# A change to a kernel

A Trainium2 kernel in Tile. Each change is traced through the code before it is run; then its result is given, and at the end why.

## The inputs

From the reference program:

~~~python
D_MODEL = 1024
BATCH = 1
SEQ = 1024
DEPTH = 2
CTX_LEN = 256
GRID_W = 64
N_MIXERS = 3
MIXER_POOL = 0
MIXER_ATTN = 1
MIXER_RET = 2
POOL_WINDOWS = (2, 4, 8, 16)
POOL_GROUP = D_MODEL // 4
ATTN_HEADS = 8
ATTN_KV_HEADS = 2
ATTN_HEAD_DIM = D_MODEL // ATTN_HEADS
ATTN_GROUP = ATTN_HEADS // ATTN_KV_HEADS
Q_BLOCK = 128
ROPE_THETA = 10000.0
RET_HEADS = 4
RET_DK = D_MODEL // RET_HEADS
RET_DV = 2 * D_MODEL // RET_HEADS
RET_CHUNK = 128
D_FF = 2816
CONV_WIDTH = 3
EPS = 1e-6
kernel_name = 'hybrid_pool_gqa_retention_convffn_dit'
_drawn_inputs = setup_inputs
def setup_inputs(seed: int = 0) -> dict:
    key = jax.random.key(seed)
    ks = jax.random.split(key, 22)
    n_pool, n_attn, n_ret = _layer_counts()
    d = D_MODEL
    def nrm(k, shape):
        return jax.random.normal(k, shape, jnp.float32)
    def w(k, shape, fan_in, gain=1.0):
        return nrm(k, shape) * (gain * fan_in ** -0.5)
    def ones_noise(k, shape):
        return 1.0 + 0.05 * nrm(k, shape)
    decay_base = jnp.asarray(np.log(2.0 ** (5 + np.arange(RET_HEADS)) - 1.0).astype(np.float32))
    return {
        'x': nrm(ks[0], (BATCH, SEQ, d)),
        'c': nrm(ks[1], (BATCH, d)),
        'ctx': nrm(ks[2], (BATCH, CTX_LEN, d)),
        'c_ctx': nrm(ks[3], (d,)),
        'ada_w': w(ks[4], (DEPTH, d, 6 * d), d, 0.5),
        'ada_b': 0.01 * nrm(ks[5], (DEPTH, 6 * d)),
        'norm_w': ones_noise(ks[6], (DEPTH, 2, d)),
        'pool_w': w(ks[7], (n_pool, 4, POOL_GROUP, POOL_GROUP), POOL_GROUP),
        'pool_b': 0.01 * nrm(ks[8], (n_pool, d)),
        'pool_scale': ones_noise(ks[9], (n_pool, d)),
        'attn_w_qkv': w(ks[10], (n_attn, d, (ATTN_HEADS + 2 * ATTN_KV_HEADS) * ATTN_HEAD_DIM), d),
        'attn_q_gain': ones_noise(ks[11], (n_attn, ATTN_HEAD_DIM)),
        'attn_k_gain': ones_noise(ks[12], (n_attn, ATTN_HEAD_DIM)),
        'attn_w_o': w(ks[13], (n_attn, ATTN_HEADS * ATTN_HEAD_DIM, d), ATTN_HEADS * ATTN_HEAD_DIM),
        'ret_w_in': w(ks[14], (n_ret, d, 2 * RET_HEADS * RET_DK + 2 * RET_HEADS * RET_DV), d),
        'ret_decay_logit': decay_base[None, None, :] + 0.1 * nrm(ks[15], (n_ret, 2, RET_HEADS)),
        'ret_gn_w': ones_noise(ks[16], (n_ret, RET_HEADS * RET_DV)),
        'ret_w_out': w(ks[17], (n_ret, RET_HEADS * RET_DV, d), RET_HEADS * RET_DV),
        'ffn_w_up': w(ks[18], (DEPTH, d, 2 * D_FF), d),
        'ffn_conv_w': w(ks[19], (DEPTH, CONV_WIDTH, 2 * D_FF), CONV_WIDTH),
        'ffn_conv_b': 0.01 * nrm(ks[20], (DEPTH, 2 * D_FF)),
        'ffn_w_down': w(ks[21], (DEPTH, D_FF, d), D_FF),
    }
def setup_inputs(seed=0):
    import zlib
    import numpy as np
    out = dict(_drawn_inputs(seed))
    spreads = {}
    factors = {'ctx': 8.0,
     'c_ctx': 3.441,
     'ada_b': 3.839,
     'pool_b': 8.0,
     'pool_scale': 3.914,
     'attn_q_gain': 8.0,
     'attn_k_gain': 8.0,
     'ffn_conv_b': 8.0}
    for name, (base, spread) in spreads.items():
        noise = np.random.default_rng([zlib.crc32(name.encode()), seed]).standard_normal(out[name].shape)
        drawn = base * np.exp(spread * noise) if base else spread * noise
        out[name] = __import__('jax').numpy.asarray(drawn.astype(out[name].dtype))
    for name, factor in factors.items():
        out[name] = (out[name] * factor).astype(out[name].dtype)
    return out
~~~

## The kernel

This version passes the check below. Parts that the changes do not touch are left out, as marked.

~~~python
from contextlib import ExitStack
import numpy as np
import concourse.bass as bass
import concourse.tile as tile
from concourse import mybir
from concourse.masks import make_identity
from concourse._compat import with_exitstack
F32 = mybir.dt.float32
F32R = mybir.dt.float32r
AF = mybir.ActivationFunctionType
ALU = mybir.AluOpType
AX = mybir.AxisListType
# ... lines 13 to 17 left out
LAT = 1024
CTX = 256
TOK = LAT + CTX
NT = TOK // P
NLT = LAT // P
# ... lines 23 to 25 left out
KVH = 2
HD = 128
# ... lines 28 to 33 left out
TM = 176
# ... lines 35 to 47 left out
def _band_table():
# ... lines 49 to 51 left out
    for g, w in enumerate(WINDOWS):
# ... lines 53 to 64 left out
def backbone(ctx: ExitStack, tc: tile.TileContext, io, out: bass.AP):
# ... lines 66 to 113 left out
    tm_lat, tm_ctx = at(TM, NLT, D), at(TM + 4 * NLT, NT - NLT, D)
    def tm(i, *cut):
        v = tm_lat[:, i] if i < NLT else tm_ctx[:, i - NLT]
        return v[:, cut[0] : cut[1]] if cut else v
    def tm_pair(i):
        return tm_lat[:, i : i + 2] if i < NLT else tm_ctx
# ... lines 120 to 125 left out
    def split(hi, lo, src, lo_eng=None):
        nc.scalar.copy(hi, src)
        (lo_eng or nc.gpsimd).tensor_tensor(out=lo, in0=src, in1=hi.bitcast(F32), op=ALU.subtract)
# ... lines 129 to 152 left out
    scaled = [at(112 + 2.125 * (3 + i), BAND) for i in range(NT)]
# ... lines 154 to 163 left out
    for i in range(NT):
        src = x_in[i * P : (i + 1) * P] if i < NLT else ctx_in[(i - NLT) * P : (i - NLT + 1) * P]
        nc.sync.dma_start(tm(i), src)
# ... lines 167 to 208 left out
    def rows_in(src, a, b):
        pt, n = one(), b - a
        nc.tensor.transpose(pt[:, 0:n], src[0:n], ident[0:n, 0:n])
# ... lines 212 to 224 left out
    def to_row(src, n, r, ps, stg):
        nc.tensor.transpose(ps[0 : n * KT, 0:P], src, ident)
# ... lines 227 to 257 left out
    ss, mm_, rs, tt_ = (st[:, q, 0:NT] for q in range(4))
# ... lines 259 to 266 left out
    def make_bands():
        o = 0
        for v in (1, 2):
            eng = nc.vector if v == 1 else nc.gpsimd
            eng.tensor_copy(bands[v], bands[0])
            for g, w in enumerate(WINDOWS):
# ... lines 273 to 277 left out
    def scale_band(i):
        v = 1 if i in (0, NLT) else 2 if i in (NLT - 1, NT - 1) else 0
        nc.vector.tensor_scalar(out=scaled[i], in0=bands[v], scalar1=rs[:, i : i + 1], scalar2=1.0,
                                op0=ALU.mult, op1=ALU.mult)
    def window(kt, o, n):
# ... lines 283 to 294 left out
        for q, (i, a, b, sh) in enumerate(parts):
# ... lines 296 to 298 left out
        split(hi, lo, ps[:, 0:n], nc.vector)
# ... lines 300 to 317 left out
    def mix(i):
        s = int(i >= NLT)
# ... lines 320 to 326 left out
    def mix_out(i, eng):
        y = ys()
        nc.vector.tensor_tensor(out=y, in0=mixps.pop(i), in1=mixrow[int(i >= NLT)], op=ALU.mult)
        eng.tensor_tensor(out=tm(i), in0=tm(i), in1=y, op=ALU.add)
    zs = at(152, KT, 32)
    def shift_a():
        nc.gpsimd.memset(zs, 0.0)
        for s in range(2):
            sh = mod[:, 0, 0, s]
            for g, w in enumerate(WINDOWS):
# ... lines 337 to 352 left out
    def add_bias(i, eng):
        eng.tensor_tensor(out=tm(i), in0=tm(i), in1=brow[int(i >= NLT)], op=ALU.add)
# ... lines 355 to 377 left out
    for i in range(NT):
# ... lines 379 to 381 left out
    on(20.5, lambda: rstd_of(5, NT))
    for i in range(NT):
# ... lines 384 to 391 left out
    for q, u in enumerate(units0[:5]):
# ... lines 393 to 409 left out
    for n, i in enumerate((0, 1, 8, 9, 2, 3, 4, 5, 6, 7)):
# ... lines 411 to 414 left out
    for n, i in enumerate((8, 9, 0, 1, 2, 3, 4, 5, 6, 7)):
# ... lines 416 to 433 left out
        acts = sorted(acts, key=lambda a: a[0])
# ... lines 435 to 460 left out
    place = {(j, op): slots[4 * j + n] for j in range(2) for n, op in enumerate(PLAIN)}
    place.update({(j, op): slots[(8 * (j - 1) + n) % 12] for j in range(2, NJ) for n, op in enumerate(OPS)})
# ... lines 463 to 472 left out
    def w0_make(j, op):
# ... lines 474 to 477 left out
        src = {"a11": a11, "a12": a12, "a21": a21, "a22": a22, "s1": sfa, "s2": sfb, "s3": sfa, "s4": sfb}[op]
# ... lines 479 to 485 left out
        split(*place[j, op], src)
# ... lines 487 to 514 left out
    def conv_ops(l, j, half, dst, src, n):
        cv, f = conv[l], half * NJ + j
        def ident():
            nc.scalar.activation(dst, src, AF.Identity, scale=cv[:, 1, f : f + 1], bias=cv[:, 3, f : f + 1])
        def tap(t):
            d = t - 1
            lo, hi = max(0, -d), min(n, n - d)
            nc.vector.scalar_tensor_tensor(out=dst[:, lo:hi], in0=src[:, lo + d : hi + d], scalar=cv[:, t, f : f + 1],
# ... lines 523 to 614 left out
    def put(items, j=None, p=None, every=0, also=()):
        also = list(also)
        t0 = span(pe)
        for n, item in enumerate(items):
# ... lines 619 to 652 left out
    acts = [(1, lambda: rstd_of(4, NLT))] + [(2, lambda i=i: norm2(i, i > 5)) for i in range(4, NLT)]
    acts += [(t_man, lambda: ctx.enter_context(tc.manual_schedule()))]
    acts += [(t_lat + 0.01 * q, lambda q=q: t0_subs(q)) for q in range(HK)]
    acts += [(t_lat + 2 + n, lambda m=m: t0_hi(m)) for n, m in enumerate((1, 0, 2, 3))]
    acts += [(t_lat + 6 + n, lambda m=m: t0_lo(m)) for n, m in enumerate((1, 0, 2, 3))]
    for j, t in ((0, end0), (1, end1)):
        acts += ctx_acts(j, end[j, "Gb"], end[j, "Vb"]) + lat_acts(j, t - 0.7 + 1.3 * j, t - 0.7, t + 4 + 6 * j, 3.8 + 4.5 * j)
    acts += [(t_raw + 0.1 * n, lambda op=op: w0_make(1, op)) for n, op in enumerate(PLAIN)]
    t_made = 0
    for j in range(2, NJ):
        if j < last:
            acts.append((max(t_made, use[j, "a11"][0] - 9) + 0.01, lambda j=j: w0_load(j + 1)))
        for n, op in enumerate(OPS):
# ... lines 666 to 697 left out
    def d0_split(n):
        if n < len(seq0):
            w, u = dw_raw.pop(n), dg_raw.pop(n)
            ws, gs = wd0(), tuple(x[:, 0 : u.shape[1]] for x in g0_sp())
            split(*gs, u, nc.vector)
            split(*ws, w)
# ... lines 704 to 721 left out
    def d0_out(i, half):
        c = half * 512
        v = tm(i, c, c + 512)
        nc.vector.tensor_tensor(out=v, in0=bank(BANKS0[i][half]), in1=g2rows[int(i >= NLT)][:, c : c + 512], op=ALU.mult)
# ... lines 726 to 755 left out
    def ada_reduce(u):
# ... lines 757 to 760 left out
        def add_up():
            ps = small()[:, 0:256]
            for s, acc in enumerate(av):
# ... lines 764 to 788 left out
    vlat, vc = at(TM + 32, NLT, KVH * HD), at(156, NT - NLT, KVH * HD)
# ... lines 790 to 796 left out
    def wq_split(cg, q, eng=None):
        hi, lo = (w[:, 2 * q : 2 * q + 2] for w in wq[cg])
        split(hi, lo, wraws.pop((cg, q)), eng)
    def stream(i):
        return int(i >= NLT)
# ... lines 802 to 820 left out
    def turn_tile(i, l, sub, xh, f, hi, lo, banks, on_act=False):
        for hf in range(2):
            turn_half(i, l, sub, hf, xh, f, banks(), on_act)
        split(hi, lo, f.rearrange("p (k t) -> p k t", k=KT))
    def prep_a(i):
        if i < NLT:
# ... lines 827 to 832 left out
    def prep_b(i, hf, pt, on_act=False):
        turn_half(i, 1, 0, hf, xh_, xf_, pt, on_act)
        if hf:
            split(*h1s[i % 2], xf_.rearrange("p (k t) -> p k t", k=KT), None if i else nc.vector)
# ... lines 837 to 839 left out
    def project(i, cg, bank_=None):
# ... lines 841 to 848 left out
        def evac():
            if cg < 2:
                nc.scalar.copy(qk[:, 4 * cg : 4 * cg + 4].rearrange("p h d -> p (h d)"), ps[0])
            else:
                nc.scalar.copy(qk[:, HEADS:NH].rearrange("p h d -> p (h d)"), ps[0][:, 0:256])
                nc.scalar.copy(vlat[:, i] if i < NLT else vc[:, i - NLT], ps[0][:, 256:512])
        return [(T3, lambda k=k: mm(k)) for k in range(KT)] + [(0, evac)]
    def shape_qk(i, which, part):
        lat = i < NLT
        h0, h1 = (0, HEADS) if which == "q" else (HEADS, NH)
        nh = h1 - h0
        qk = qks[i % 2]
        qv, tmp = qk[:, h0:h1], (qtmp7 if i == NLT - 1 and which == "q" else qtmp)[:, h0:h1]
        h_ = hs[:, :, 2 * (i % 2) + (which == "q"), 0:nh]
        if part == 0:
            nc.scalar.activation(tmp, qv, AF.Square)
            nc.vector.tensor_reduce(out=h_[:, 0], in_=tmp, axis=AX.X, op=ALU.add)
            rstd_a(h_[:, 0], HD, h_[:, 2])
            return
        if part == 1:
            rstd_b(h_[:, 0], HD, *(h_[:, q] for q in range(1, 4)))
            (nc.gpsimd if i == NLT - 1 and which == "q" else nc.vector).tensor_tensor(out=qv, in0=qv, in1=h_[:, 2, :, None].broadcast_to([P, nh, HD]), op=ALU.mult)
        eng = nc.gpsimd if which == "q" else nc.vector
        if part == 1:
            eng.tensor_tensor(out=qv, in0=qv, in1=gain[:, int(which == "k"), None].broadcast_to([P, nh, HD]),
                              op=ALU.mult)
            return
        for op in rope_ops(i, which) if lat else ():
            op()
    def rope_ops(i, which):
        late = i == NLT - 1 and which == "q"
        dve = nc.gpsimd if i >= NLT - 2 and which == "q" else nc.vector
# ... lines 881 to 903 left out
    def turn_k(i, pt=None):
# ... lines 905 to 908 left out
        split(kth[:, :, i * P : (i + 1) * P], ktl[:, :, i * P : (i + 1) * P], kv_, nc.vector)
    nc.vector.tensor_scalar(out=gain[:, 0], in0=gain[:, 0], scalar1=HD ** -0.5, scalar2=None, op0=ALU.mult)
    def shape_acts(i, which, *times):
        return [(t, lambda p=p: shape_qk(i, which, p)) for p, t in enumerate(times[: 3 if i < NLT else 2])]
    base = span(pe)
# ... lines 914 to 920 left out
    acts += [(base + 0.3, lambda: row_in(g2rows[1], 1)), (base + 0.2, lambda: row_in(g2rows[0], 0))]
    acts += [(base + 8 + q, lambda q=q: ada_load(q)) for q in range(2)]
    outs0 = [i for tiles in GROUPS0 for i in tiles]
    acts += [(base + 60 + n, lambda i=i: x0_get(i)) for n, i in enumerate(outs0[:2])]
    ada_ops = {u: [op for n, e in enumerate(ada_list) if e[0] == u for op in ada_op(n)] for u in range(6)}
    starts = {}
    def out_acts(i, t):
        n = outs0.index(i)
        r = [(t + 0.05 + 0.01 * half, lambda half=half: d0_out(i, half)) for half in range(2)]
        return r + ([(t + 0.08, lambda: x0_get(outs0[n + 2]))] if n + 2 < NT else [])
    t23 = Ring((bank(2), bank(3)))
    tp = Ring(bank(b) for b in (5, 6, 7))
    for g, tiles in enumerate(GROUPS0):
# ... lines 934 to 955 left out
        for a, i in enumerate(tiles):
# ... lines 957 to 963 left out
    acts += [(ta + 8 + 4.5 * n, op) for n, op in enumerate(op for u in range(3) for op in ada_ops[u])]
    acts += [(tb + 3, lambda: setattr(small, "items", [bank(4), bank(5)]))]
    acts += [(tc_ + 3, lambda: setattr(small, "items", [bank(2), bank(3)]))]
    for u, t in enumerate((tb + 12, tb + 60, tc_ + 10)):
        acts += [(t + 9 * n, fn) for n, fn in enumerate(ada_reduce(u))]
# ... lines 969 to 972 left out
    acts += [(tail + 1 + 0.1 * q, lambda q=q: wq_load(0, q)) for q in range(4)]
    acts += [(tail + 7 + 4 * q, lambda q=q: (wq_split(0, q), wq_load(1, q))) for q in range(4)]
    base = span(pe)
    acts += [(base + 0.5 + 1.5 * q, lambda q=q: wq_split(1, q, nc.vector if q % 2 else None)) for q in range(4)]
    acts += shape_acts(8, "k", tail + 13, tail + 15.5, 0) + [(base - 3, lambda: rope_in(0))]
    acts += shape_acts(9, "k", base + 0.3, base + 2, 0)
    for i in range(NLT - 1):
        body = project(i, 2)
        if i > 1:
            body += [(0.9, lambda i=i: turn_q(i - 2, tp))]
        if i == 0:
            body.insert(5, (0.2, lambda: turn_k(8)))
        if i == 1:
            body.insert(5, (0.2, lambda: turn_k(0)))
        body += prep_items(i + 1, tp) + project(i, 0)
        if i == 0:
            body += [(0.2, lambda: turn_k(9))]
        body += project(i, 1)
        acts += [(base + 16, lambda i=i: rope_in(i + 1))]
        acts += shape_acts(i, "k", base + (7.5 if i else 5.45), base + 9.5, base + 10)
        if i + 2 < NLT:
            acts += [(base + 7.2, lambda i=i: prep_a(i + 2)), (base + 10.5, lambda i=i: prep_s(i + 2))]
        end = base + span(body)
        acts += shape_acts(i, "q", *(end + 0.1, end + 1.5, end + (13 if i < NLT - 2 else 14)))
        if i:
            body += [(0.2, lambda i=i: turn_k(i))]
        pe += body
        base += span(body)
    NHG = HEADS // KVH
    NU = NLT * KVH
    vh, vl = hl(0, NT, KVH * HD)
    probs = [at(o, TOK) for o in (20, 25, 148, 104, 153, 96, TM + 32, 137, 142)]
    qsp = [(at(30, NHG, P, r=True), at(109, NHG, P, r=True)), (at(TM + 37, NHG, P, r=True), at(101, NHG, P, r=True))]
    qsp1 = hl(32, NHG, P)
    pts = Ring(hl(o, 512) for o in (160, 164, 168, 172))
    ptb = Ring(bank(b) for b in (5, 6))
    woh, wol = hl(32, KT, D)
    woraw = Ring([at(132, D)])
    def q_split(u):
        i, kv = divmod(u, KVH)
        qh, ql = qsp1 if u == 1 else qsp[u % 2]
        split(qh, ql, tm(i, kv * 512, (kv + 1) * 512).rearrange("p (h t) -> p h t", h=NHG))
    def score(u, h):
        i, kv = divmod(u, KVH)
        qh, ql = qsp1 if u == 1 else qsp[u % 2]
        par = h % 2
        parts = ((0, 512), (512, 512), (1024, 256)) if par == 0 else ((256, 512), (768, 512), (0, 256))
        for o, n in parts:
            mm3(psum[:, par * TOK + o : par * TOK + o + n], qh[:, h], ql[:, h],
                kth[:, kv, o : o + n], ktl[:, kv, o : o + n], True, True)
    def soft_max(u, h):
        par = h % 2
        pb, s_ = probs[(4 * u + h) % len(probs)], stt[:, 4 * (u % 2) + h]
        nc.vector.tensor_scalar(out=pb, in0=psum[:, par * TOK : (par + 1) * TOK], scalar1=-1.0, scalar2=None,
                                op0=ALU.mult, op1=ALU.min, accum_out=s_[:, 0:1])
    def soft_exp(u, h):
        pb, s_ = probs[(4 * u + h) % len(probs)], stt[:, 4 * (u % 2) + h]
        nc.scalar.activation(pb, pb, AF.Exp, scale=-1.0, bias=s_[:, 0:1], accum_out=s_[:, 1:2])
    def soft_div(u, h):
        pb, s_ = probs[(4 * u + h) % len(probs)], stt[:, 4 * (u % 2) + h]
        nc.vector.reciprocal(s_[:, 2:3], s_[:, 1:2])
        nc.gpsimd.tensor_scalar(out=pb, in0=pb, scalar1=s_[:, 2:3], scalar2=1.0, op0=ALU.mult, op1=ALU.mult)
    turned = {}
    def turn_p(n):
        u, k = divmod(n, NT)
        pt = ptb()
        for h in range(NHG):
            nc.tensor.transpose(pt[:, h * P : (h + 1) * P], probs[(4 * u + h) % len(probs)][:, k * P : (k + 1) * P], ident)
        turned[n] = pts()
        split(*turned[n], pt, nc.vector)
    def pv(n):
        u, k = divmod(n, NT)
        i, kv = divmod(u, KVH)
        ph, pl = turned.pop(n)
        mm3(bank(7), vh[:, k, kv * HD : (kv + 1) * HD], vl[:, k, kv * HD : (kv + 1) * HD], ph, pl, k == 0, k == NT - 1)
        if k == NT - 1:
            nc.scalar.copy(tm(i, kv * 512, (kv + 1) * 512), bank(7))
    wos = {}
    def wo_load(k):
        wos[k] = woraw()
# ... lines 1053 to 1060 stand in the diff
    p70, p71 = project(i7, 0), project(i7, 1, bank(7))
    pe += project(i7, 2) + [(0.9, lambda: turn_q(i7 - 2, ptb))] + p70 + p71[:5] + [(0.2, lambda: turn_k(i7, ptb()))] + p71[5:]
    ahead = [(0, h) for h in range(NHG)] + [(1, 0), (1, 1)]
    for n, e in enumerate(ahead):
        t = span(pe) + TS
        pe += [(TS, lambda e=e: score(*e))]
        acts += [(t - 0.1, lambda e=e: soft_max(*e))]
# ... lines 1068 to 1075 stand in the diff
    grow, g2r, xr = at(104, D), at(128, D), at(148, D)
    def out_split(i):
        split(*osp[i % 2], tm(i).rearrange("p (h t) -> p h t", h=KT))
    def xr_load(i):
        nc.sync.dma_start(xr, x2_d[i * P : (i + 1) * P])
    def out_begin():
        row_in(grow, 2)
        out_split(0)
        xr_load(0)
        nc.scalar.activation(st[:, 3, 0:1], eps, AF.Sqrt)
    heads = {7: 1, 0: 2, 2: 3, 5: 0}
    NTOT = NU * NT
    small.items = ptb.items
    for q in range(2):
        ada_load(ADA0 + q)
    def ada_add(n):
        nc.gpsimd.tensor_tensor(out=accs[4], in0=accs[4], in1=ada_row1(n), op=ALU.add)
        if n + 2 < len(ada_list):
            ada_load(n + 2)
    extra = {}
    slots = [n for n in range(NT, NTOT) if n % NT in (4, 8)]
    for n, t in zip(range(ADA0, len(ada_list)), slots):
        u, k = ada_list[n]
        extra.setdefault(t, []).append(ada_ops[u][k])
        if k:
            extra.setdefault(t + 1, []).append(lambda n=n: ada_add(n))
        sums = ada_reduce(u) if k == KT - 1 else ()
        for m, fn in enumerate(sums):
            extra.setdefault(t + 5 + 5 * m, []).append(fn)
    wo_at = {2: 0, 4: 1, 6: 2, 8: 3, 10: 4, 13: 5, 14: 6, 15: 7}
    pend = [ahead[5]]
    side = {n: lambda i=i, hf=hf: turn_q(i, ptb, (hf,)) for n, i, hf in ((1, i7 - 1, 0), (3, i7 - 1, 1), (16, i7, 0), (19, i7, 1))}
    side[NTOT - NT] = out_begin
    side.update(zip((4, 6, 7, 9, 11, 13), [lambda: shape_qk(i7, "q", 1)] + rope_ops(i7, "q")))
    for n in range(NTOT):
        u, k = divmod(n, NT)
        if n + LOOK < NTOT:
            turn_p(n + LOOK)
        new = []
        if k in heads:
            h = heads[k]
            us = u + (2 if h < 2 else 1)
            if us < NU:
                score(us, h)
                new.append((us, h))
        pv(n)
        for e in pend:
            soft_exp(*e)
        divs, pend = pend, []
        for e in new:
            soft_max(*e)
        for e in divs:
            soft_div(*e)
        pend = new
        if k == 0 and u + 2 < NU:
            q_split(u + 2)
        if n in side:
            side[n]()
        for fn in extra.get(n, ()):
            fn()
        if u in wo_at and k == 1:
            wo_load(wo_at[u])
        if u in wo_at and k == 6:
            wo_split(wo_at[u])
    h3 = {0: (at(112, KT, 512, r=True), at(0, KT, 512, r=True)), 512: (at(16, KT, 512, r=True), at(152, KT, 512, r=True))}
    xh_ = at(132, D)
    mmb = Ring(bank(b) for b in (0, 1, 2, 3))
    tp = Ring(bank(b) for b in (4, 5, 6, 7))
    def out_half(i, half):
        oh, ol = osp[i % 2]
        ps = mmb()
        c = half * 512
        for k in range(KT):
            mm3(ps, oh[:, k], ol[:, k], woh[:, k, c : c + 512], wol[:, k, c : c + 512], k == 0, k == KT - 1)
        v = tm(i, c, c + 512)
        nc.vector.tensor_tensor(out=v, in0=ps, in1=grow[:, c : c + 512], op=ALU.mult)
        nc.vector.tensor_tensor(out=v, in0=v, in1=xr[:, c : c + 512], op=ALU.add)
    late_lo = []
    def turn3(i):
        f = tm(i)
# ... lines 1156 to 1158 left out
        if i == NLT - 2:
# ... lines 1160 to 1162 left out
        else:
            split(hi, lo, f.rearrange("p (k t) -> p k t", k=KT), nc.vector if i == NLT - 1 else None)
# ... lines 1165 to 1203 left out
    def w_split(j, which):
        if which == 5:
            split(*gate_of(j), wraw[j, 0])
        else:
            split(*sums_of(j)[which], sf_of(j)[which] if which < 4 else wraw[j, 1][:, HK:])
# ... lines 1209 to 1227 left out
    def up_acts(j, end):
# ... lines 1229 to 1231 left out
        def ident(half):
            f = half * NJ + j
            src = psum[:, b[1] * 512 : (b[1] + 2) * 512] if half == 0 else psum[:, 4 * 512 : 6 * 512]
            nc.scalar.activation(cs1[half], src, AF.Identity, scale=cv[:, 1, f : f + 1], bias=cv[:, 3, f : f + 1])
# ... lines 1236 to 1281 left out
    for i in range(NLT):
        if i + 1 < NLT:
# ... lines 1284 to 1288 left out
        if i + 1 < NLT:
# ... lines 1290 to 1292 left out
        if i == NLT - 1:
# ... lines 1294 to 1297 left out
        if i == NLT - 2:
            split(*value_early, wraw[0, 1])
# ... lines 1300 to 1307 left out
    pe.insert(10, (0.9, lambda: turn3(NLT - 1)))
# ... lines 1309 to 1319 left out
    acts = [(2, lambda: w_split(1, 1)), (4, lambda: t_op(0, 0, nc.vector)), (8, lambda: w_split(1, 2))]
    acts += [(8.1 + 0.1 * m, lambda m=m: t_op(m, 0, nc.vector)) for m in (1, 2, 3)]
    acts += [(9 + 0.1 * m, lambda m=m: t_op(m, 1, nc.vector)) for m in range(4)]
    acts += [(14 + 0.1 * n, lambda m=m, q=q: t_hi(m, q)) for n, (m, q) in enumerate(((1, 0), (0, 0), (1, 1), (0, 1)))]
    acts += [(18.5, lambda: t_lo(1, nc.vector)), (18.6, lambda: t_lo(0, nc.vector))]
    acts += [(18.7, lambda: w_split(1, 3)), (18.8, lambda: w_split(1, 0)), (18.9, lambda: w_load(2)), (20, lambda: w_split(1, 4)), (20.1, lambda: w_split(2, 5))]
    acts += [(19 + 0.1 * n, lambda m=m, q=q: t_hi(m, q)) for n, (m, q) in enumerate(((2, 0), (2, 1), (3, 0), (3, 1)))]
# ... lines 1327 to 1329 left out
    for j in range(2, NJ):
# ... lines 1331 to 1333 left out
        for q, which in enumerate((5, 1, 0, 2, 3, 4)):
# ... lines 1335 to 1355 left out
    def dn_split(n):
        if n < len(seq):
            w, u = dn_raw.pop(n)
            ws, gs = wd_sp(), tuple(x[:, 0 : u.shape[1]] for x in g_sp())
            split(*gs, u, nc.vector)
            split(*ws, w)
# ... lines 1362 to 1378 left out
    base = span(pe)
# ... lines 1380 to 1383 left out
    acts += [(base - 1, lambda: dn_split(2)), (base - 0.9, lambda: dn_load(6)), (base - 3, lambda: row_in(g2r, 3))]
    t = base
    AHEAD = 3
    for g, tiles in enumerate(GROUPS):
# ... lines 1388 to 1403 left out
        for a, i in enumerate(tiles):
# ... lines 1405 to 1431 left out
~~~

## The check

Each version is built for the chip and then run in the instruction-level simulator with its race detector on. The run must end, and the outputs must be finite and agree with the reference within bounds. A version can fail by a data race, a semaphore race, a deadlock, NaN or inf, wrong values, a read of memory that it has not written, or a refusal by the build. The simulator fills memory that was never written with NaN and refuses most reads of bytes that still belong to an earlier tile. Tile gives a tile its slot at its first write; tiles of one tag take their slots in the order in which the code first writes them, while other ready work may be reordered; a deadlock over slots is found when the kernel is built. The race detector takes semaphore waits and drains, with what follows from them, as order. Queue order serves between TensorE's matmuls and transposes, except in the row-tile case below; on another engine it does not order a compute instruction's write after an earlier compute instruction's read, whatever the distance. It also counts as data races, when nothing orders them, two engines on one PSUM bank and 32-partition quadrant, reads included; two matmuls from different row tiles of one tiling mode into one bank and quadrant; and two Pool instructions in which different Q7 cores both read or both write the same 16 partitions, the cores being counted from each operand's start partition. A wait on an engine's compute instruction covers its earlier compute instructions. Most reads of SBUF or PSUM bytes last written under another tensor's name are refused, padding included.

## Change 1, to the kernel above

~~~diff
--- before.py
+++ after.py
@@ -1053,8 +1053,8 @@
         nc.sync.dma_start(wos[k], io["attn_w_o"][0, k * P : (k + 1) * P])
     def wo_split(k):
         split(woh[:, k], wol[:, k], wos.pop(k))
-    def v_split(a, b, src):
-        split(vh[:, a:b], vl[:, a:b], src, nc.vector)
+    def v_split(k):
+        split(vh[:, k : k + 2], vl[:, k : k + 2], vlat[:, k : k + 2] if k < NLT else vc)
     LOOK = 3
     TS, TT = 2.5 * T3, 0.44
     i7 = NLT - 1
@@ -1068,8 +1068,8 @@
         if n < 5:
             acts += [(t, lambda e=e: soft_exp(*e)), (t + 2.4, lambda e=e: soft_div(*e))]
     acts += shape_acts(i7, "k", base + 5.3, base + 6.5, base + 7)
-    acts += [(base + 6, lambda: q_split(0)), (base + 11.5, lambda: q_split(1)), (base + 19.5, lambda: v_split(0, NLT, vlat)),
-             (base + 22, lambda: v_split(NLT, NT, vc)), (base + 22.1, lambda: shape_qk(i7, "q", 0))]
+    acts += [(base + 6, lambda: q_split(0)), (base + 11.5, lambda: q_split(1)), (base + 16.7, lambda: shape_qk(i7, "q", 0))]
+    acts += [(base + 18.5 + 1.6 * q, lambda k=k: v_split(k)) for q, k in enumerate((8, 0, 2, 4, 6))]
     pe += [(TT, lambda n=n: turn_p(n)) for n in range(LOOK)]
     play(pe, acts)
     osp = [hl(96, KT, P), hl(140, KT, P)]
~~~

### Trace

1. The hunks, in order.
   - `v_split(a, b, src)` becomes `v_split(k)`. It takes two planes of `vh`, `vl` per call, with source `vlat[:, k:k+2]` or `vc`. The subtract moves from VectorE to the GpSimd default of `split`.
   - The two calls at base+19.5 (planes 0..7) and base+22 (planes 8, 9) become five at base+18.5, 20.1, 21.7, 23.3 and 24.9, for k = 8, 0, 2, 4, 6.
   - `shape_qk(i7, "q", 0)` moves from base+22.1 to base+16.7. It touches `qks[1]`, `qtmp7` and `hs`.

2. Shapes and coverage. k=8 gives `vh[:, 8:10]`, [128, 2, 256], against `vc`, `at(156, NT - NLT, KVH * HD)`, of the same shape. k=0, 2, 4, 6 cover planes 0..7 from `vlat`. All ten planes are written once, and `lambda k=k` binds each index. Closed.

3. Engine legality. `nc.scalar.copy(hi, src)` and `nc.gpsimd.tensor_tensor` touch only SBUF, since `vlat`, `vc`, `vh` and `vl` are all `at`/`hl` views. The bar on GpSimd and PSUM is not met. Every operand spans the same 128 partitions, so each Pool core stays in its own 16. The Trainium skill (GPSIMD engine) calls for a wait only where a Pool read crosses to partitions another core wrote; here the hi half comes from ScalarE, through a tracked dependency. Closed.

4. Are V sources overwritten before a later split? In KiB, `vlat` is 208..216, plane k at 208+k; `vc` is 156..158. `probs` entries take 5 KiB each. `probs[4]` is 153..158 and covers `vc`. `probs[6]` is 208..213 and covers `vlat` planes 0..4. `qsp[1]` starts at 213 and covers planes 5 and 6.

5. Who writes these, and when? `T3` is in omitted lines. The passing act at base+5.45 for i=0 must follow 8*T3+0.2, so T3 should be below about 0.656; three 512-column streams suggest about 0.64. The projections end at base + 24*T3 + 1.1, about base+16.5. The score for `ahead[4]` = (1, 0) ends 12.5*T3 later, near base+24.5. Its `soft_max` writes `probs[4]` near 24.4, and `vc` was split at 18.5. Doing k=8 first closes this.

6. `probs[6]` belongs to (1, 2), which is scored in the main loop at n=0 after `play(pe, acts)` has issued everything, the split at 24.9 included. `qsp[1]` is first written by `q_split(3)` at n=10, since u=1 uses `qsp1`. A GpSimd read followed by a VectorE or ScalarE write is a cross-engine dependency, which Tile waits for. Closed.

7. Destinations. `vh` is 0..10 and `vl` 10..20. If former projection weights lie there, the last projection matmul is issued by about base+16.5, or 16.7 at T3=0.65. The first split, at 18.5, is later in either case. `probs[0]` starts at 20, and `qsp[0]` and `qsp1` start at 30 and 32. No overlap.

8. Does every V read follow the splits? `pv(0)` reads `vh[:, 0]` in the main loop, after `play`. `turn_p(0..2)` does not read V. A split at 24.9 queued behind `soft_div` on GpSimd costs time, not order. Closed.

9. The moved square. Part 0 runs `nc.scalar.activation(tmp, qv, AF.Square)` over heads 0..7 of `qks[1]`. Heads 4..7 come from `nc.scalar.copy(qk[:, 4 * cg : 4 * cg + 4]...)`, the zero-length `evac` item ending `p71`. Does base+16.7 follow it? The items before it sum to 24*T3 + 0.9 + 0.2: 16.46 at T3=0.64, 16.70 at 0.65, 16.8 at 0.655. At 0.64 the square follows by 0.24. At 0.65 it is a tie decided by the omitted `play`; issued early, it would square tile 5's heads and give wrong norms. The constants 5.3 (against 8*T3) and 11.5 (against 16*T3+0.9) leave margins of 0.18 and 0.36 at 0.64, so 16.7 fits that pattern. The deciding `T3` line is left out, so this stays a modest risk.

10. `qtmp7` and `hs`. The address of `qtmp7` is left out. Its part 0 content is reduced at once into `h_[:, 0]`, in slot 2*1+1=3, while the "k" work of tile 7 uses slot 2. Part 1 of tile 7's q stays at n=4, so the statistic need only survive as before; tile 5's q part 1 ended a body earlier. Whether `qtmp7` covers bytes live between 16.7 and 22.1 cannot be settled from printed lines. V sources are unlikely, because those bytes become `probs[6]` and `probs[4]` around the time the late rope work runs.

11. Weighing. The V changes close by address and time. The riskiest new access is the early square of `qks[1]`. The closing line is `p71`'s `evac`, at about base+16.46 if T3 is 0.64. If that estimate fails, stale heads would give wrong values. The forecast is a pass.

Verdict before the run: it passes the check (chance of passing: 77 in 100).

### Result

The version passed the check.

## Why change 1 passed

A near version read memory that it had not written, or went out of bounds:

~~~text
RuntimeError: Attempt to read data for sbuf tensor a159744_512_1118 (id: 181) accessed memory that's potentially conflicting with
  - a156672_1280_1129 (line 98, id: 191)
~~~

From that version to this one:

~~~diff
--- before.py
+++ after.py
@@ -1070,5 +1070,5 @@
     acts += shape_acts(i7, "k", base + 5.3, base + 6.5, base + 7)
     acts += [(base + 6, lambda: q_split(0)), (base + 11.5, lambda: q_split(1)), (base + 16.7, lambda: shape_qk(i7, "q", 0))]
-    acts += [(base + 18.5 + 1.6 * q, lambda q=q: v_split(2 * q)) for q in range(NT // 2)]
+    acts += [(base + 18.5 + 1.6 * q, lambda k=k: v_split(k)) for q, k in enumerate((8, 0, 2, 4, 6))]
     pe += [(TT, lambda n=n: turn_p(n)) for n in range(LOOK)]
     play(pe, acts)
~~~

The tight place is the context half of V. `vc` is `at(156, NT - NLT, KVH * HD)`, 156 to 158 KiB, inside `probs[4]` at 153 to 158. `soft_max(1, 0)` first writes `probs[4]` in the `ahead` loop, at the end of its score. That end is base + 36.5*T3 + 1.1, about base + 24.5 if the unprinted `T3` is near 0.64.

In the near version, `v_split(2 * q)` reached k = 8 last, at 18.5 + 6.4 = base + 24.9. By then `probs[4]` had taken the bytes. The message fits exactly: 159744 = 156 * 1024 with 512 elements is `vc`, and 156672 = 153 * 1024 with 1280 elements is `probs[4]`.

The passing line `enumerate((8, 0, 2, 4, 6))` splits `vc` at base + 18.5. The late places go to `vlat`, whose bytes, in the printed lines, are retaken only by `probs[6]`, first written by `soft_max(1, 2)` at n = 0, and by `qsp[1]`, through `q_split(3)` at n = 10. Both come after `play(pe, acts)`.

The deciding rule, that most reads of bytes last written under another tensor's name are refused, comes from the check and the message. Tile's semaphores follow issue order, so they cannot restore a source that is overwritten before its reader is issued.

On a chip. No chip run of this version is shown, and a pass in the simulator leaves that open.

The trace in hindsight. The forecast was right. Steps 4 and 5 decided it: they put `probs[4]` over `vc`, timed the `soft_max` write near base + 24.4 and the `vc` split at 18.5. Step 6 closed the other half with `probs[6]` and `qsp[1]`. The recount gives 24*T3 + 1.1 = 16.46 at 0.64 and 36.5*T3 + 1.1 = 24.46, less 0.1 for the act. Steps 5, 7 and 9 rest on a guessed `T3`, step 7 also on unprinted weight places, and step 10 on the unprinted `qtmp7` address. The pass settles, for the simulator, that the early square gave no wrong values and that `qtmp7` destroyed no bytes still needed.

To carry over. When a copy out of a buffer with reused bytes is cut into pieces and spread over time, find the first overwrite of each piece's source and order the pieces by that deadline, not by index.
